# Moving the HGRN level sum to GpSimd as an add tree, with double-buffered masked scores, and splitting the projection step's wait into a rounded-weight part and a remainder part

A Trainium2 kernel in raw Bass, reviewed for correctness before it was run.

## The reference

~~~python
import jax, jax.numpy as jnp
from jax import lax
import numpy as np
D_MODEL = 4096
BATCH = 1
SEQ = 256
DEPTH = 1
CHUNK = 64
WINDOW = 128
WIN_CHUNKS = WINDOW // CHUNK
ATTN_HEAD_DIM = 128
ATTN_Q_HEADS = D_MODEL // 256
ATTN_KV_HEADS = ATTN_Q_HEADS // 4
ATTN_WIDTH = ATTN_Q_HEADS * ATTN_HEAD_DIM
KV_WIDTH = ATTN_KV_HEADS * ATTN_HEAD_DIM
HGRN_HEADS = D_MODEL // 256
HGRN_EXPAND = 128
HGRN_HEAD_V = 128
HGRN_WIDTH = HGRN_HEADS * HGRN_EXPAND
HGRN_V_WIDTH = HGRN_HEADS * HGRN_HEAD_V
SPLITS = (ATTN_WIDTH, KV_WIDTH, KV_WIDTH, ATTN_WIDTH,
          HGRN_WIDTH, HGRN_WIDTH, HGRN_V_WIDTH, HGRN_V_WIDTH,
          D_MODEL, D_MODEL)
N_IN = int(sum(SPLITS))
SPLIT_POINTS = tuple(int(p) for p in np.cumsum(SPLITS)[:-1])
EPS = 1e-6
kernel_name = "hybrid_swa_sink_hgrn2_gated_merge"
def rmsnorm(x, gain):
    xf = x.astype(jnp.float32)
    y = xf * lax.rsqrt(jnp.mean(xf * xf, axis=-1, keepdims=True) + EPS)
    return (y * gain.astype(jnp.float32)).astype(x.dtype)
def _band(t, n_chunks):
    parts = [jnp.pad(t, ((0, 0), (j, 0), (0, 0), (0, 0), (0, 0)))[:, :n_chunks]
             for j in range(WIN_CHUNKS - 1, -1, -1)]
    return jnp.concatenate(parts, axis=2)
def window_sink_attention(q, k, v, sinks):
    B, S, _ = q.shape
    n_chunks = S // CHUNK
    grp = ATTN_Q_HEADS // ATTN_KV_HEADS
    qc = q.reshape(B, n_chunks, CHUNK, ATTN_KV_HEADS, grp, ATTN_HEAD_DIM)
    kb = _band(k.reshape(B, n_chunks, CHUNK, ATTN_KV_HEADS, ATTN_HEAD_DIM), n_chunks)
    vb = _band(v.reshape(B, n_chunks, CHUNK, ATTN_KV_HEADS, ATTN_HEAD_DIM), n_chunks)
    scale = ATTN_HEAD_DIM ** -0.5
    scores = jnp.einsum('bnckgd,bnmkd->bnkgcm', qc, kb).astype(jnp.float32) * scale
    shift = jnp.repeat(jnp.arange(WIN_CHUNKS - 1, -1, -1), CHUNK)
    valid = (jnp.arange(n_chunks)[:, None] - shift[None, :]) >= 0
    scores = jnp.where(valid[None, :, None, None, None, :], scores, -jnp.inf)
    sink = sinks.astype(jnp.float32).reshape(1, 1, ATTN_KV_HEADS, grp, 1, 1)
    m = jnp.maximum(jnp.max(scores, axis=-1, keepdims=True), sink)
    p = jnp.exp(scores - m)
    p = p / (jnp.sum(p, axis=-1, keepdims=True) + jnp.exp(sink - m))
    o = jnp.einsum('bnkgcm,bnmkd->bnckgd', p.astype(v.dtype), vb)
    return o.reshape(B, S, ATTN_WIDTH)
def hgrn2_chunkwise(q, f, i, lb):
    B, S, _ = q.shape
    n_chunks = S // CHUNK
    qf = jax.nn.silu(q.astype(jnp.float32))
    fg = lb + (1.0 - lb) * jax.nn.sigmoid(f.astype(jnp.float32))
    kf = 1.0 - fg
    gf = jnp.log(fg)
    vf = i.astype(jnp.float32)
    def to_chunks(t, d):
        return t.reshape(B, n_chunks, CHUNK, HGRN_HEADS, d).transpose(1, 0, 3, 2, 4)
    causal = jnp.tril(jnp.ones((CHUNK, CHUNK), dtype=bool))
    def step(state, xs):
        qc, kc, gc, vc = xs
        G = jnp.cumsum(gc, axis=2)
        diff = G[:, :, :, None, :] - G[:, :, None, :, :]
        decay = jnp.exp(jnp.where(causal[:, :, None], diff, -jnp.inf))
        attn = jnp.einsum('bhtk,bhsk,bhtsk->bhts', qc, kc, decay)
        o = (jnp.einsum('bhts,bhsv->bhtv', attn, vc)
             + jnp.einsum('bhtk,bhkv->bhtv', qc * jnp.exp(G), state))
        G_last = G[:, :, -1:, :]
        state = (jnp.exp(G_last[:, :, 0, :])[..., None] * state
                 + jnp.einsum('bhsk,bhsv->bhkv', kc * jnp.exp(G_last - G), vc))
        return state, o
    s0 = jnp.zeros((B, HGRN_HEADS, HGRN_EXPAND, HGRN_HEAD_V), jnp.float32)
    _, o = lax.scan(step, s0, (to_chunks(qf, HGRN_EXPAND), to_chunks(kf, HGRN_EXPAND),
                               to_chunks(gf, HGRN_EXPAND), to_chunks(vf, HGRN_HEAD_V)))
    return o.transpose(1, 0, 3, 2, 4).reshape(B, S, HGRN_HEADS, HGRN_HEAD_V)
def setup_inputs(seed: int = 0) -> dict:
    key = jax.random.key(seed)
    ks = jax.random.split(key, 10)
    f32 = jnp.float32
    x = jax.random.normal(ks[0], (BATCH, SEQ, D_MODEL), f32)
    norm_gain = 1.0 + 0.02 * jax.random.normal(ks[1], (DEPTH, D_MODEL), f32)
    w_in = jax.random.normal(ks[2], (DEPTH, D_MODEL, N_IN), f32) * D_MODEL ** -0.5
    attn_sinks = 0.5 * jax.random.normal(ks[3], (DEPTH, ATTN_Q_HEADS), f32)
    lb_logits = jax.random.normal(ks[4], (DEPTH + 1, HGRN_WIDTH), f32)
    hgrn_norm_gain = 1.0 + 0.02 * jax.random.normal(ks[5], (DEPTH, HGRN_V_WIDTH), f32)
    w_up_attn = jax.random.normal(ks[6], (DEPTH, ATTN_WIDTH, D_MODEL), f32) * ATTN_WIDTH ** -0.5
    w_up_hgrn = jax.random.normal(ks[7], (DEPTH, HGRN_V_WIDTH, D_MODEL), f32) * HGRN_V_WIDTH ** -0.5
    w_out = jax.random.normal(ks[8], (DEPTH, D_MODEL, D_MODEL), f32) * D_MODEL ** -0.5
    final_norm_gain = 1.0 + 0.02 * jax.random.normal(ks[9], (D_MODEL,), f32)
    return {"x": x, "norm_gain": norm_gain, "w_in": w_in, "attn_sinks": attn_sinks,
            "lb_logits": lb_logits, "hgrn_norm_gain": hgrn_norm_gain,
            "w_up_attn": w_up_attn, "w_up_hgrn": w_up_hgrn, "w_out": w_out,
            "final_norm_gain": final_norm_gain}
def reference(x, norm_gain, w_in, attn_sinks, lb_logits, hgrn_norm_gain,
              w_up_attn, w_up_hgrn, w_out, final_norm_gain):
    B, S, _ = x.shape
    lower_bounds = jnp.cumsum(jax.nn.softmax(lb_logits.astype(jnp.float32), axis=0), axis=0)
    for l in range(DEPTH):
        h = rmsnorm(x, norm_gain[l])
        proj = jnp.einsum('bsd,dn->bsn', h, w_in[l])
        qa, ka, va, za, qb, fb, ib, zb, ga, gb = jnp.split(proj, SPLIT_POINTS, axis=-1)
        a = window_sink_attention(qa, ka, va, attn_sinks[l]) * jax.nn.silu(za)
        ob = hgrn2_chunkwise(qb, fb, ib, lower_bounds[l])
        ob = ob * lax.rsqrt(jnp.mean(ob * ob, axis=-1, keepdims=True) + EPS)
        ob = ob.reshape(B, S, HGRN_V_WIDTH) * hgrn_norm_gain[l].astype(jnp.float32)
        b = ob.astype(x.dtype) * jax.nn.silu(zb)
        y = (jax.nn.sigmoid(ga) * jnp.einsum('bsc,cd->bsd', a, w_up_attn[l])
             + jax.nn.sigmoid(gb) * jnp.einsum('bsc,cd->bsd', b, w_up_hgrn[l]))
        x = x + jnp.einsum('bsd,de->bse', y, w_out[l])
    return rmsnorm(x, final_norm_gain)
_drawn_inputs = setup_inputs
def setup_inputs(seed=0):
    import zlib
    import numpy as np
    out = dict(_drawn_inputs(seed))
    spreads = {}
    factors = {'norm_gain': 5.871, 'attn_sinks': 8.0, 'hgrn_norm_gain': 8.0, 'final_norm_gain': 2.81}
    for name, (base, spread) in spreads.items():
        noise = np.random.default_rng([zlib.crc32(name.encode()), seed]).standard_normal(out[name].shape)
        drawn = base * np.exp(spread * noise) if base else spread * noise
        out[name] = __import__('jax').numpy.asarray(drawn.astype(out[name].dtype))
    for name, factor in factors.items():
        out[name] = (out[name] * factor).astype(out[name].dtype)
    return out
~~~

## The kernel before

This version passed the check below.

Parts that the change does not touch are left out, as marked.

~~~python
from contextlib import ExitStack
import concourse.bass as bass
from concourse import mybir
P = 128
F32 = mybir.dt.float32
F32R = mybir.dt.float32r
ALU = mybir.AluOpType
ACT = mybir.ActivationFunctionType
AX = mybir.AxisListType
AX_X = AX.X
SEQ = 256
TT = SEQ // P
D = 4096
KT = D // P
HD = 128
HEADS = 16
KVH = 4
GH = 4
GROUPS = HEADS // GH
CHUNK = 64
CHUNKS = SEQ // CHUNK
BLK = GH * HD
WID = HEADS * HD
UT = WID // P
NB = D // BLK
EPS = 1e-6
SCALE = float(HD) ** -0.5
C_QA, C_KA, C_VA, C_ZA = 0, WID, WID + KVH * HD, WID + 2 * KVH * HD
C_QB = C_ZA + WID
C_FB, C_IB, C_ZB = C_QB + WID, C_QB + 2 * WID, C_QB + 3 * WID
C_GA = C_ZB + WID
C_GB = C_GA + D
HALVES = [P // 2 >> i for i in range(7)]
NL = len(HALVES)
INNER = range(1, NL - 1)
L_G = len(INNER)
L_END = L_G + 1
L_X = L_END + 1
SEEN = P + CHUNK
NEAR = P + P // 2
T_LEV = 0
T_DIAG = T_LEV + NL * P // 2
T_AM = T_DIAG + P
T_SCAN = T_AM + P + SEEN
T_ID = T_SCAN + SEQ
T_MEAN = T_ID + P
T_ALL = T_MEAN + P
X_CUTS = [0, 512, 1536, 2560, D]
SQ = 512
SQ_N = D // SQ
SQ_AT = [4 + 3 * i for i in range(SQ_N)]
FINAL = [0, BLK] + [D - BLK - i * 2 * BLK for i in (2, 1, 0)] + [D]
RING = 4
N_HG = GROUPS * 4 * KT
N_KV = N_HG + 2 * KT
N_AT = N_KV + GROUPS * 2 * KT
N_GATE = 2 * KT + 2 * UT
N_MERGE = N_AT + NB * N_GATE
Y_AT = [0, 2] + [GH * (j - 1) for j in range(2, NB)]
# ... lines 60 to 66 left out
def build(nc, x, norm_gain, w_in, attn_sinks, lb_logits, hgrn_norm_gain, w_up_attn, w_up_hgrn,
          w_out, final_norm_gain, tables, out):
    ctx = ExitStack()
    with ctx:
        def sb(name, shape, dt=F32):
            return ctx.enter_context(nc.sbuf_tensor(name, shape, dt))
        def sem(name):
            return ctx.enter_context(nc.semaphore(name))
# ... lines 75 to 89 left out
        sink = sb("sink", [P, HEADS])
        ssq = sb("ssq", [P, TT, NB])
        small = sb("small", [P, 16])
        sums = sb("sums", [P, TT, SQ_N])
        eps_t = sb("eps_t", [P, 1])
        def at(base, name, shape, dt=F32):
            n = 4
            for s in shape[1:]:
                n *= s
            return nc.alloc_sbuf_tensor_at(name, shape, dt, offset=base), base + n
        a_hi, b1 = at(region_base, "a_hi", [P, UT, SEQ], F32R)
        a_lo, b2 = at(b1, "a_lo", [P, UT, SEQ], F32R)
        b_hi, b3 = at(b2, "b_hi", [P, UT, SEQ], F32R)
        b_lo, _ = at(b3, "b_lo", [P, UT, SEQ], F32R)
        decay, q = at(region_base, "decay", [P, L_X + 1, SEQ])
        lev_m, q = at(q, "lev_m", [P, NL + 1, P])
        at_m, q = at(q, "at_m", [P, TT, P])
        fg, q = at(q, "fg", [P, SEQ])
        kf, q = at(q, "kf", [P, SEQ])
        gl, q = at(q, "gl", [P, SEQ])
        qn, q = at(q, "qn", [P, TT, NEAR])
        cross, q = at(q, "cross", [P, P])
        iv, q = at(q, "iv", [P, TT, HD])
        osq, q = at(q, "osq", [P, SEQ])
        rs, q = at(q, "rs", [P, SEQ])
        bb1, q = at(q, "bb1", [P, SEQ])
        bb2, q = at(q, "bb2", [P, SEQ])
        turn_h, q = at(q, "turn_h", [P, TT, BLK])
        assert q <= b2
        x_in, q = at(region_base, "x_in", [P, TT, D])
        vrow, q = at(q, "vrow", [80, P])
        lbw, q = at(q, "lbw", [P, 80])
        xr, q = at(region_base, "xr", [P, TT, D])
        fgain, q = at(q, "fgain", [P, D])
        sq_o, q = at(q, "sq_o", [P, BLK])
        proj, _ = at(proj_base, "proj", [P, NB, GH * SEQ])
        sq_x, q = at(proj_base, "sq_x", [P, SQ])
        sq_v, q = at(q, "sq_v", [P, SQ])
        q = proj_base + 4 * 4 * GH * SEQ
        s_sb, q = at(q, "s_sb", [P, P + SEQ])
        p_t, q = at(q, "p_t", [P, 3, P])
# ... lines 131 to 143 left out
        acc = ctx.enter_context(nc.psum_tensor("acc", [P, 2, 2 * BLK], F32))
        lev = ctx.enter_context(nc.psum_tensor("lev", [P, 2 * 512], F32))
        mis = ctx.enter_context(nc.psum_tensor("mis", [P, 512], F32))
        outp = ctx.enter_context(nc.psum_tensor("outp", [P, 512], F32))
# ... lines 148 to 151 left out
        tile0_done = sem("tile0_done")
        ident_in, tab_in, vec_in, sink_in = sem("ident_in"), sem("tab_in"), sem("vec_in"), sem("sink_in")
        x_landed = [sem(f"x_landed{i}") for i in range(len(X_CUTS) - 1)]
        eps_set = sem("eps_set")
        xsq, xsq_v = sem("xsq"), sem("xsq_v")
        xs_sum, xs_root, xs_rs = sem("xs_sum"), sem("xs_root"), sem("xs_rs")
        x_tr, h_hi_done, h_lo_done = sem("x_tr"), sem("h_hi_done"), sem("h_lo_done")
        vec_tr, vec_ready = sem("vec_tr"), sem("vec_ready")
        lb_chain, lb_exp, lb_ready = sem("lb_chain"), sem("lb_exp"), sem("lb_ready")
        sig_f_done = sem("sig_f_done")
        staged, turned = sem("staged"), sem("turned")
        silu_done, i_copied, kv_copied, qa_copied = sem("silu_done"), sem("i_copied"), sem("kv_copied"), sem("qa_copied")
        fg_done, kf_done, ln_done, g_done = sem("fg_done"), sem("kf_done"), sem("ln_done"), sem("g_done")
        dec_args, dec_done, dec_mul, iv_done = sem("dec_args"), sem("dec_done"), sem("dec_mul"), sem("iv_done")
        levels_done, cross_done, cross_copied = sem("levels_done"), sem("cross_done"), sem("cross_copied")
        ends_used, masked, att_done = sem("ends_used"), sem("masked"), sem("att_done")
        ho_done, osq_done, mean_done, root_done, rs_done = sem("ho_done"), sem("osq_done"), sem("mean_done"), sem("root_done"), sem("rs_done")
        bb1_done, bb2_done, b_hi_done, b_lo_done = sem("bb1_done"), sem("bb2_done"), sem("b_hi_done"), sem("b_lo_done")
        qvw_done, score_done, s_masked, mx_done, negm_done = sem("qvw_done"), sem("score_done"), sem("s_masked"), sem("mx_done"), sem("negm_done")
        unseen_zero = sem("unseen_zero")
        p_exp, den_done, rden_done, p_norm = sem("p_exp"), sem("den_done"), sem("rden_done"), sem("p_norm")
        p_tr, pt_copied, pv_done, aa_done, a_hi_done, a_lo_done = sem("p_tr"), sem("pt_copied"), sem("pv_done"), sem("aa_done"), sem("a_hi_done"), sem("a_lo_done")
        sig_a_done, sig_b_done, ya_done, yb_part, y_done = sem("sig_a_done"), sem("sig_b_done"), sem("ya_done"), sem("yb_part"), sem("y_done")
        y_turned, y_back = sem("y_turned"), sem("y_back")
        y_hi_done, y_lo_done = sem("y_hi_done"), sem("y_lo_done")
        xr_in = [sem("xr_in0"), sem("xr_in1")]
        res_done, rsq_done, gained = sem("res_done"), sem("rsq_done"), sem("gained")
        fs_sum, fs_root, fs_rs, stored = sem("fs_sum"), sem("fs_root"), sem("fs_rs"), sem("stored")
        fin_0, fin_1 = sem("fin_0"), sem("fin_1")
        ident = tab[:, T_ID:T_ID + P]
        x_rows = x.rearrange("b (t p) d -> p (b t) d", p=P)
# ... lines 183 to 187 left out
        g_view = decay[:, L_G, :]
        def level_scores(t, i):
            half = P // 2
            if i == 0:
# ... lines 192 to 196 left out
            return o.rearrange("p (c m) -> p c m", m=HALVES[i])
        def late_half(ap, i):
            return ap.rearrange("p (c two m) -> p c two m", two=2, m=HALVES[i])[:, :, 1, :]
        def near_scores(t):
            return lev[:, (t + 1) * 512 - NEAR:(t + 1) * 512]
        spots = [lev[:, 0:512], lev[:, 512:1024], mis[:, :], outp[:, :]]
# ... lines 203 to 214 left out
        def _(sp):
            sp.dma_start(vrow[0:32, :], norm_gain.rearrange("a (c p) -> (a c) p", p=P)).then_inc(vec_in, 16)
            sp.dma_start(tab[:, T_ID:], tables[:, T_ID:]).then_inc(ident_in, 16)
            def load_x(i):
                cols = slice(X_CUTS[i], X_CUTS[i + 1])
                sp.dma_start(x_in[:, :, cols], x_rows[:, :, cols]).then_inc(x_landed[i], 16)
            def load_steps(n, w, col, steps, first=0):
                with sp.Fori(0, steps // (2 * RING)) as c:
                    for r in range(RING):
                        sp.wait_ge(lo_ready, c * (2 * RING) + n(2 * r - 2 * RING + 2))
                        sp.dma_start(raw[:, r, :, :], w[:, bass.ds(c * (2 * RING) + (first + 2 * r), 2), bass.ds(col, BLK)]
                                     ).then_inc(w_landed[r], 16)
            def load_first(w, col):
                for r in range(RING):
                    load_x(r)
                    sp.dma_start(raw[:, r, :, :], w[:, 2 * r:2 * r + 2, bass.ds(col, BLK)]).then_inc(w_landed[r], 16)
                sp.dma_start(tab[:, 0:T_ID], tables[:, 0:T_ID]).then_inc(tab_in, 16)
                with sp.Fori(1, KT // (2 * RING)) as c:
                    for r in range(RING):
                        sp.wait_ge(lo_ready, c * (2 * RING) + (2 * r - 2 * RING + 2))
                        sp.dma_start(raw[:, r, :, :], w[:, bass.ds(c * (2 * RING) + 2 * r, 2), bass.ds(col, BLK)]
                                     ).then_inc(w_landed[r], 16)
# ... lines 237 to 252 left out
            fgain_rows = final_norm_gain.rearrange("(a d) -> a d", a=1).broadcast_to([P, D])
            def load_tail(n, par):
                cols = bass.ds(n * BLK, BLK)
                sp.dma_start(xr[:, :, cols], x_rows[:, :, cols]).then_inc(xr_in[par], 16)
                sp.dma_start(fgain[:, cols], fgain_rows[:, cols]).then_inc(xr_in[par], 16)
            load_steps(count(N_MERGE), w_out_r, 0, KT // 2)
            sp.wait_ge(pe_done, N_MERGE)
            load_tail(0, 0)
            load_steps(count(N_MERGE + KT // 2), w_out_r, 0, KT // 2, first=KT // 2)
            load_tail(1, 1)
            load_steps(count(N_MERGE + KT), w_out_r, BLK, KT)
            with sp.Fori(1, NB // 2) as m:
                for b in range(2):
                    load_tail(m * 2 + b, b)
                    load_steps(count(N_MERGE + b * KT, 2 * KT, m), w_out_r, m * (2 * BLK) + b * BLK, KT)
            for i in range(len(FINAL) - 1):
                cols = slice(FINAL[i], FINAL[i + 1])
                for t, fin in enumerate((fin_0, fin_1)):
                    sp.wait_ge(fin, i + 1)
                    sp.dma_start(out_rows[:, t, cols], xr[:, t, cols]).then_inc(stored, 16)
            sp.wait_ge(stored, (len(FINAL) - 1) * TT * 16)
        @block.tensor
        def _(pe):
            def step_t(n, k, par, r_hi, r_lo, kt, last, free):
                s = k % RING
                if kt == 0 and free is not None:
                    pe.wait_ge(*free)
                pe.wait_ge(lo_ready, n(k + 1))
                for c in range(GH):
                    o = acc[:, par, c * SEQ:(c + 1) * SEQ]
                    cols = slice(c * HD, (c + 1) * HD)
                    first = kt == 0 and c % 2 == 0
                    nc.tensor.matmul(o, w_hi[:, s, cols], r_hi[:, kt, :], start=first, stop=False)
                    nc.tensor.matmul(o, w_hi[:, s, cols], r_lo[:, kt, :], start=False, stop=False)
                    m = nc.tensor.matmul(o, w_lo[:, s, cols], r_hi[:, kt, :], start=False, stop=last and c % 2 == 1)
                m.then_inc(pe_done, 1)
            def step_r(n, k, par, l_hi, l_lo, kt, last, free, rows_done=None):
                s = k % RING
                if kt == 0 and free is not None:
                    pe.wait_ge(*free)
                pe.wait_ge(lo_ready, n(k + 1))
                for t in range(TT):
                    o = acc[:, par, t * BLK:(t + 1) * BLK]
                    tok = slice(t * P, (t + 1) * P)
                    nc.tensor.matmul(o, l_hi[:, kt, tok], w_hi[:, s, :], start=kt == 0, stop=False)
                    nc.tensor.matmul(o, l_lo[:, kt, tok], w_hi[:, s, :], start=False, stop=False)
                    m = nc.tensor.matmul(o, l_hi[:, kt, tok], w_lo[:, s, :], start=False, stop=last)
                    if last and t == 0 and rows_done is not None:
                        m.then_inc(rows_done, 1)
                m.then_inc(pe_done, 1)
            def turn(par, rows_sb, n_staged):
                pe.wait_ge(staged, n_staged)
                for t in range(TT):
                    for c in range(GH):
                        m = nc.tensor.transpose(acc[:, par, c * SEQ + t * P:c * SEQ + (t + 1) * P],
                                                rows_sb[:, t, c * P:(c + 1) * P], ident)
                m.then_inc(turned, 1)
            def levels(t):
                tok = slice(t * P, (t + 1) * P)
                for i in INNER:
                    nc.tensor.matmul(level_scores(t, i), decay[:, i - 1, tok], late_half(decay[:, i - 1, tok], i),
                                     start=True, stop=True)
                nc.tensor.matmul(near_scores(t), kf[:, tok], qn[:, t, :], start=True, stop=True).then_inc(levels_done, 1)
            def hgrn_side(k, hd):
                if k == 14:
                    pe.wait_ge(dec_mul, hd(1))
                    nc.tensor.matmul(outp[:, SEQ:SEQ + P], decay[:, L_X, 0:P], decay[:, L_X, P:SEQ],
                                     start=True, stop=True).then_inc(cross_done, 1)
# ... lines 321 to 326 left out
                if k == 22:
                    pe.wait_ge(iv_done, hd(1))
                    pe.wait_ge(cross_copied, hd(1))
                    pe.wait_ge(att_done, hd(0) * 2 + 2)
                    nc.tensor.matmul(outp[:, 0:P], iv[:, 0, :], at_m[:, 0, :], start=True, stop=True)
                    nc.tensor.matmul(outp[:, P:SEQ], iv[:, 1, :], at_m[:, 1, :], start=True, stop=False)
                    m = nc.tensor.matmul(outp[:, P:SEQ], iv[:, 0, :], cross[:, :], start=False, stop=True)
                    m.then_inc(ho_done, 1)
                if k == 24:
                    pe.wait_ge(osq_done, hd(1))
                    nc.tensor.matmul(mis[:, 0:SEQ], tab[:, T_MEAN:T_MEAN + P], osq[:, :],
                                     start=True, stop=True).then_inc(mean_done, 1)
            def attn_side(k, hd, g):
                if k == 1:
                    pe.wait_ge(qvw_done, hd(1))
                    keys = k_att[:, bass.ds(g, 1), :].rearrange("p one t -> p (one t)")
                    nc.tensor.matmul(lev[:, 0:P], qw[:, 0:P], keys[:, 0:P], start=True, stop=True)
                    nc.tensor.matmul(lev[:, P:P + SEEN], qw[:, P:SEQ], keys[:, SEQ - SEEN:], start=True, stop=True).then_inc(score_done, 1)
                if k == 8:
                    pe.wait_ge(unseen_zero, 1)
                    pe.wait_ge(p_norm, hd(1))
                    for i in range(3):
                        m = nc.tensor.transpose(mis[:, i * P:(i + 1) * P], s_sb[:, i * P:(i + 1) * P], ident)
                    m.then_inc(p_tr, 1)
                if k == 11:
                    pe.wait_ge(pt_copied, hd(1))
                    nc.tensor.matmul(outp[:, 0:P], vw[:, 0, :], p_t[:, 0, :], start=True, stop=True)
                    nc.tensor.matmul(outp[:, P:SEQ], vw[:, 0, :], p_t[:, 1, :], start=True, stop=False)
                    nc.tensor.matmul(outp[:, P:SEQ], vw[:, 1, :], p_t[:, 2, :], start=False, stop=True).then_inc(pv_done, 1)
            pe.wait_ge(vec_in, 48)
            pe.wait_ge(ident_in, 16)
            nc.tensor.transpose(outp[:, 0:80], vrow[0:80, :], ident[0:80, 0:80]).then_inc(vec_tr, 1)
            def input_pair(p):
                pe.wait_ge(x_landed[x_piece(2 * p * P)], 16)
                if p == 3:
                    pe.wait_ge(vec_ready, 1)
                if p >= 4:
                    pe.wait_ge(h_lo_done, p - 3)
                for i in range(2):
                    for t in range(TT):
# ... lines 367 to 370 left out
            def hgrn_group(n, g, hd, nt, side):
                before = [(i_copied, g), (silu_done, g * 2), (sig_f_done, g + 1), (silu_done, g * 2 + 1)]
                for b in range(4):
                    free = before[b] if side or b >= 2 else None
                    for k in range(KT):
                        kk = b * KT + k
                        if not side and b == 0 and k % 2 == 0:
                            pe.wait_ge(h_lo_done, k // 2 + 1)
                        step_r(n, kk, b % 2, h_hi, h_lo, k, k == KT - 1, free)
                        if k == 16 and (side or b) and b < 3:
# ... lines 381 to 451 left out
        def _(act):
# ... lines 453 to 576 left out
            for b in range(4):
                for k in range(KT):
                    round_step(n, b * KT + k)
                    if k == 12:
# ... lines 581 to 584 left out
                        elif b == 2:
                            act.wait_ge(pe_done, n(2 * KT))
                            scaled(v_att, 1, ACT.Copy).then_inc(kv_copied, 1)
                        else:
                            stage(turn_h, 0, n(3 * KT), ACT.Copy)
                    if k == 21:
                        if b == 0:
                            hgrn_turned(3, 1, 3 * GROUPS, last_set)
                        elif b == 1:
                            act.wait_ge(turned, 3 * GROUPS + 1)
                            nc.scalar.activation(k_att[:, :, :], acc[:, 0, :].rearrange("p (h t) -> p h t", h=GH), ACT.Copy).then_inc(kv_copied, 1)
                        elif b == 3:
                            act.wait_ge(turned, 3 * GROUPS + 2)
                            nc.scalar.activation(flat(0), acc[:, 0, :], ACT.Copy).then_inc(qa_copied, 1)
                    hgrn_side(k, lambda i, b=b: (GROUPS - 1) * GH + b + i, GROUPS, last_set, b)
            with hinted(act, GROUPS) as g:
# ... lines 601 to 603 left out
                for b in range(2):
                    for k in range(KT):
# ... lines 606 to 610 left out
                        if k == 12 and b == 0:
                            act.wait_ge(turned, nt(1))
                            nc.scalar.activation(flat(((g + 1) % 2) * 2 + 1), acc[:, 1, :], ACT.Copy).then_inc(silu_done, 1)
                        if k == 12 and b == 1:
                            act.wait_ge(turned, nt(2))
                            nc.scalar.activation(flat((g % 2) * 2), acc[:, 0, :], ACT.Copy).then_inc(qa_copied, 1)
                        attn_side(k % 16, lambda i, u=kk // 16: hd(u + i))
            def y_copy(j):
                act.wait_ge(y_turned, j + 1)
                nc.scalar.activation(flat(j), lev[:, :], ACT.Copy).then_inc(y_back, 1)
            def merge(n, j, side):
                for k in range(N_GATE):
# ... lines 623 to 625 left out
                    if side and k < 2 * KT:
# ... lines 627 to 630 left out
                        if k == 12:
                            act.wait_ge(turned, 5 * GROUPS + 1)
                            nc.scalar.activation(flat(((GROUPS - 1) % 2) * 2 + 1), acc[:, 1, :], ACT.Copy).then_inc(silu_done, 1)
                        attn_side(k % 16, lambda i: h0 + i)
                    if k == KT + 8:
                        act.wait_ge(pe_done, n(KT))
                        scaled(rows(j), 0, ACT.Sigmoid).then_inc(sig_a_done, 1)
                    if k == 2 * KT + 3:
                        act.wait_ge(pe_done, n(2 * KT))
                        scaled(sig_b, 1, ACT.Sigmoid).then_inc(sig_b_done, 1)
            merge(count(N_AT), 0, True)
            with hinted(act, NB) as j:
                merge(count(N_AT, N_GATE, j), j, False)
            def project(n, first, a):
                for b in range(2):
                    for k in range(KT):
# ... lines 647 to 659 left out
                                             accum_out=ssq[:, t, bass.ds(i, 1)])
                    m.then_inc(rsq_done, 1)
                    act.wait_ge(rsq_done, i * 2 + (t + 1))
            project(count(N_MERGE), True, count(0))
            with hinted(act, NB // 2) as m:
                project(count(N_MERGE, 2 * KT, m), False, count(0, 2, m))
            nc.scalar.activation(small[:, 6:7], eps_t[:, :], ACT.Sqrt)
            squares(NB - 1)
            act.wait_ge(fs_sum, 1)
            nc.scalar.activation(small[:, 2:4], small[:, 0:2], ACT.Sqrt, scale=1.0 / D, bias=eps_t[:, :]).then_inc(fs_root, 1)
            act.wait_ge(fs_rs, 1)
            act.wait_ge(gained, NB - 1)
            for i in range(len(FINAL) - 2):
                cols = slice(FINAL[i], FINAL[i + 1])
                nc.scalar.activation(xr[:, 1, cols], xr[:, 1, cols], ACT.Copy, scale=small[:, 5:6]).then_inc(fin_1, 1)
        @block.vector
        def _(dve):
            def rest_step(n, k):
                dve.wait_ge(hi_ready, n(k + 1))
                nc.vector.tensor_tensor(w_lo[:, k % RING, :], raw[:, (k // 2) % RING, k % 2, :],
                                        w_hi[:, k % RING, :].bitcast(F32), ALU.subtract).then_inc(lo_ready, 1)
            def hgrn_side(k, hd, f_count, z_count, slot, b):
                if k == 0:
                    dve.wait_ge(sig_f_done, f_count)
                    dve.wait_ge(lb_ready, 2)
                    f = heads(slot)[:, b, :]
                    nc.vector.tensor_scalar(fg[:, :], f, oml[:, bass.ds(hd(0), 1)], lb[:, bass.ds(hd(0), 1)], ALU.mult, ALU.add).then_inc(fg_done, 1)
                    dve.wait_ge(fg_done, hd(1))
                    nc.vector.tensor_scalar(kf[:, :], fg[:, :], -1.0, 1.0, ALU.mult, ALU.add).then_inc(kf_done, 1)
                if k == 3:
                    dve.wait_ge(ln_done, hd(1))
                    nc.vector.tensor_tensor_scan(g_view, tab[:, T_SCAN:T_SCAN + SEQ], gl[:, :], 0.0, ALU.mult, ALU.add).then_inc(g_done, 1)
                if k in (4, 5, 6):
                    if k == 4:
# ... lines 694 to 706 left out
                if k in (10, 11, 12, 13):
# ... lines 708 to 720 left out
                    if k == 12:
# ... lines 722 to 725 left out
                        nc.vector.tensor_tensor(decay[:, L_X, c2], g_view[:, c2], qh[:, c2], ALU.mult)
                        nc.vector.scalar_tensor_tensor(decay[:, L_X, c3], g_view[:, c3], g_view[:, 3 * CHUNK - 1:3 * CHUNK],
                                                       qh[:, c3], ALU.mult, ALU.mult).then_inc(ends_used, 1)
                        nc.vector.tensor_copy(qn[:, :, 0:P], qh.rearrange("p (t n) -> p t n", t=TT))
                    if k == 13:
                        odd = [v.rearrange("p (t c two) -> p t c two", t=TT, two=2)[:, :, :, 1] for v in (qh, fg[:, :])]
                        nc.vector.tensor_tensor(qn[:, :, P:NEAR], odd[0], odd[1], ALU.mult)
                        dve.wait_ge(ends_used, hd(1))
                        nc.vector.tensor_tensor(late_half(g_view, 0), late_half(g_view, 0), late_half(qh, 0), ALU.mult)
                        nc.vector.tensor_tensor(decay[:, L_END, :], decay[:, L_END, :], kf[:, :], ALU.mult).then_inc(dec_mul, 1)
                if k in (16, 20):
                    t = (k - 16) // 4
                    dve.wait_ge(levels_done, hd(0) * 2 + (t + 1))
                    for i in range(NL):
                        own = tab[:, T_LEV + i * P // 2:T_LEV + (i + 1) * P // 2].rearrange("p (c m) -> p c m", m=HALVES[i])
                        nc.vector.tensor_tensor(late_half(lev_m[:, i, :], i), level_scores(t, i), own, ALU.mult)
                    nc.vector.tensor_tensor(lev_m[:, NL, :], near_scores(t)[:, 0:P], tab[:, T_DIAG:T_DIAG + P],
                                            ALU.mult).then_inc(masked, 1)
                if k in (17, 21):
                    t = (k - 17) // 4
                    dve.wait_ge(masked, hd(0) * 2 + (t + 1))
                    nc.vector.tensor_reduce(at_m[:, t, :], lev_m[:, :, :].rearrange("p l t -> p t l"), AX_X, ALU.add).then_inc(att_done, 1)
                if k == 25:
                    dve.wait_ge(osq_done, hd(1))
                    dve.wait_ge(silu_done, z_count)
                    nc.vector.scalar_tensor_tensor(bb1[:, :], outp[:, 0:SEQ], vec[:, bass.ds(hd(64), 1)], heads(slot + 3)[:, b, :],
                                                   ALU.mult, ALU.mult).then_inc(bb1_done, 1)
                if k in (27, 28):
                    dve.wait_ge(root_done, hd(1))
                    tok = slice((k - 27) * P, (k - 26) * P)
                    nc.vector.reciprocal(rs[:, tok], rs[:, tok]).then_inc(rs_done, 1)
                if k == 29:
                    dve.wait_ge(rs_done, hd(0) * 2 + 2)
                    dve.wait_ge(bb1_done, hd(1))
                    nc.vector.tensor_tensor(bb2[:, :], bb1[:, :], rs[:, :], ALU.mult).then_inc(bb2_done, 1)
                if k == 31:
                    dve.wait_ge(b_hi_done, hd(1))
# ... lines 763 to 765 left out
            def attn_side(k, hd, z_count, zslot, b):
# ... lines 767 to 772 left out
                if k == 4:
                    dve.wait_ge(s_masked, hd(1))
                    nc.vector.reduce_max(mx[:, 0:1], s_sb[:, cuts[0]], AX_X)
                    nc.vector.reduce_max(mx[:, 1:2], s_sb[:, cuts[1]], AX_X).then_inc(mx_done, 1)
                    dve.wait_ge(mx_done, hd(1))
                    nc.vector.tensor_scalar(negm[:, 0:TT], mx[:, 0:TT], sink[:, bass.ds(hd(0), 1)], -1.0, ALU.max, ALU.mult
                                            ).then_inc(negm_done, 1)
                if k == 6:
                    dve.wait_ge(p_exp, hd(1))
                    nc.vector.tensor_tensor(den[:, 0:TT], rowsum[:, 0:TT], esink[:, 0:TT], ALU.add).then_inc(den_done, 1)
                    dve.wait_ge(den_done, hd(1))
                    nc.vector.reciprocal(rden[:, 0:TT], den[:, 0:TT]).then_inc(rden_done, 1)
                if k == 7:
                    dve.wait_ge(rden_done, hd(1))
                    nc.vector.tensor_scalar(s_sb[:, cuts[0]], s_sb[:, cuts[0]], rden[:, 0:1], None, ALU.mult)
                    nc.vector.tensor_scalar(s_sb[:, cuts[1]], s_sb[:, cuts[1]], rden[:, 1:2], None, ALU.mult).then_inc(p_norm, 1)
                if k == 13:
                    dve.wait_ge(pv_done, hd(1))
                    dve.wait_ge(silu_done, z_count)
                    nc.vector.tensor_tensor(aa[:, :], outp[:, 0:SEQ], heads(zslot)[:, b, :], ALU.mult).then_inc(aa_done, 1)
                if k == 15:
                    dve.wait_ge(a_hi_done, hd(1))
# ... lines 795 to 818 left out
            def lower_bound(k):
# ... lines 820 to 827 left out
                if k == 8:
                    dve.wait_ge(lb_exp, 1)
                    nc.vector.tensor_tensor(lbw[:, 48:64], lbw[:, 0:16], lbw[:, 16:32], ALU.add).then_inc(lb_chain, 1)
                    dve.wait_ge(lb_chain, 3)
                    nc.vector.reciprocal(lbw[:, 64:80], lbw[:, 48:64]).then_inc(lb_chain, 1)
                    dve.wait_ge(lb_chain, 4)
                    nc.vector.tensor_tensor(lb[:, :], lbw[:, 0:16], lbw[:, 64:80], ALU.mult).then_inc(lb_ready, 1)
                    dve.wait_ge(lb_ready, 1)
                    nc.vector.tensor_scalar(oml[:, :], lb[:, :], -1.0, 1.0, ALU.mult, ALU.add).then_inc(lb_ready, 1)
            def hgrn_group(n, hd, g, prev_slot, side):
                for b in range(4):
                    for k in range(KT):
                        if not side and b == 0 and k % 2 == 0 and k // 2 + 1 < KT // 2:
                            input_pair(k // 2 + 1)
                        if not side and b == 0:
# ... lines 843 to 845 left out
                                x_squares(SQ_AT.index(k))
                            if k == KT - 4:
                                dve.wait_ge(xsq, SQ_N)
                                dve.wait_ge(xsq_v, SQ_N)
                                for t in range(TT):
                                    nc.vector.tensor_reduce(small[:, 4 + t:5 + t], sums[:, t, :], AX_X, ALU.add).then_inc(xs_sum, 1)
                            if k == KT - 1:
                                dve.wait_ge(xs_root, 1)
                                nc.vector.reciprocal(small[:, 8:10], small[:, 6:8]).then_inc(xs_rs, 1)
                        else:
                            rest_step(n, b * KT + k)
                        if not side and b == 1:
                            lower_bound(k)
                        if not side and b == 1 and k == 0:
                            dve.wait_ge(h_lo_done, KT // 2)
                            nc.vector.memset(lev_m[:, :, :], 0.0)
                        if side:
                            hgrn_side(k, lambda i, b=b: hd(b + i), g, g * 2, prev_slot, b)
            hgrn_group(count(0), None, 0, 4, False)
            with hinted(dve, GROUPS) as g:
                hgrn_group(count(0, 4 * KT, g), count(-GH, GH, g), g, ((g + 1) % 2) * 4, True)
            last_set = ((GROUPS - 1) % 2) * 4
            n = count(N_HG)
            for b in range(4):
                for k in range(KT):
                    rest_step(n, b * KT + k)
                    hgrn_side(k, lambda i, b=b: (GROUPS - 1) * GH + b + i, GROUPS, 2 * GROUPS, last_set, b)
            nc.vector.memset(s_sb[:, P:P + SEQ - SEEN], 0.0).then_inc(unseen_zero, 1)
            with hinted(dve, GROUPS) as g:
                n = count(N_KV, 2 * KT, g)
                hd = count(-GH, GH, g)
# ... lines 877 to 881 left out
            def merge(n, j, side):
                for k in range(N_GATE):
# ... lines 884 to 889 left out
                    if k == 2 * KT + UT + 3:
                        dve.wait_ge(pe_done, n(2 * KT + UT))
                        dve.wait_ge(sig_a_done, j + 1)
                        nc.vector.tensor_tensor(flat(j), flat(j), acc[:, 0, :], ALU.mult).then_inc(ya_done, 1)
            def add_b(j, n_end):
                dve.wait_ge(pe_done, n_end)
                dve.wait_ge(sig_b_done, j + 1)
                sb_flat = sig_b[:, :, :].rearrange("p t n -> p (t n)")
                nc.vector.tensor_tensor(sb_flat, sb_flat, acc[:, 1, :], ALU.mult).then_inc(yb_part, 1)
                dve.wait_ge(yb_part, j + 1)
                dve.wait_ge(ya_done, j + 1)
                nc.vector.tensor_tensor(y_row[:, :, :].rearrange("p t n -> p (t n)"), flat(j), sb_flat, ALU.add).then_inc(y_done, 1)
            merge(count(N_AT), 0, True)
            with hinted(dve, NB) as j:
                merge(count(N_AT, N_GATE, j), j, False)
            def residual(i, par, n_end):
                cols = bass.ds(i * BLK, BLK)
                for t in range(TT):
                    if t == 0:
                        dve.wait_ge(tile0_done, i + 1)
                    else:
                        dve.wait_ge(pe_done, n_end)
                    nc.vector.tensor_tensor(xr[:, t, cols], xr[:, t, cols], acc[:, par, t * BLK:(t + 1) * BLK], ALU.add
                                            ).then_inc(res_done, 1)
            def apply_gain(i):
                dve.wait_ge(rsq_done, i * 2 + 2)
                cols = bass.ds(i * BLK, BLK)
                gv = fgain[:, cols].unsqueeze(1).broadcast_to([P, TT, BLK])
                nc.vector.tensor_tensor(xr[:, :, cols], xr[:, :, cols], gv, ALU.mult).then_inc(gained, 1)
            def project(n, first, a):
                for b in range(2):
                    for k in range(KT):
# ... lines 922 to 940 left out
            dve.wait_ge(rsq_done, 2 * NB)
            nc.vector.tensor_reduce(small[:, 0:2], ssq[:, :, :], AX_X, ALU.add).then_inc(fs_sum, 1)
            dve.wait_ge(fs_root, 1)
            nc.vector.reciprocal(small[:, 4:6], small[:, 2:4]).then_inc(fs_rs, 1)
            dve.wait_ge(gained, NB - 1)
            dve.wait_ge(fs_rs, 1)
            for i in range(len(FINAL) - 2):
                cols = slice(FINAL[i], FINAL[i + 1])
                nc.vector.tensor_scalar(xr[:, 0, cols], xr[:, 0, cols], small[:, 4:5], None, ALU.mult).then_inc(fin_0, 1)
            last = slice(D - BLK, D)
            for t, fin in enumerate((fin_0, fin_1)):
# ... lines 952 to 955 left out
_INS = ["x", "norm_gain", "w_in", "attn_sinks", "lb_logits", "hgrn_norm_gain", "w_up_attn", "w_up_hgrn",
# ... lines 957 to 975 left out
def kernel(**inputs):
# ... lines 977 to 982 left out
    for name in _INS:
        a = _np.ascontiguousarray(inputs[name])
        arrays[f"in_{name}_dram"] = a
        args.append(nc.dram_tensor(f"in_{name}_dram", a.shape, _mybir.dt.from_np(a.dtype), kind="ExternalInput").ap())
    arrays["tables_dram"] = constant_tables(_np)
    args.append(nc.dram_tensor("tables_dram", (P, T_ALL), _mybir.dt.float32, kind="ExternalInput").ap())
    args.append(nc.dram_tensor("out_0_dram", (1, SEQ, D), _mybir.dt.float32, kind="ExternalOutput").ap())
# ... lines 990 to 993 left out
~~~

## The change

The change takes the eight-term reduction of masked level scores off the Vector engine and runs it on the idle GpSimd engine as a three-stage pairwise add. `lev_m` gets one copy per token tile so that masking of the second tile can overlap the sum of the first. The scratch buffer `part` shares the bytes of `bb1` and `bb2`, which are live at other times. On the tensor engine, `step_r` starts the four matmuls that need only `w_hi` as soon as `hi_ready` arrives, and waits for `lo_ready` only before the two `w_lo` matmuls; the unused `step_t` is dropped.

~~~diff
--- before.py
+++ after.py
@@ -101,9 +101,9 @@
         a_lo, b2 = at(b1, "a_lo", [P, UT, SEQ], F32R)
         b_hi, b3 = at(b2, "b_hi", [P, UT, SEQ], F32R)
         b_lo, _ = at(b3, "b_lo", [P, UT, SEQ], F32R)
         decay, q = at(region_base, "decay", [P, L_X + 1, SEQ])
-        lev_m, q = at(q, "lev_m", [P, NL + 1, P])
+        lev_m, q = at(q, "lev_m", [P, TT, NL + 1, P])
         at_m, q = at(q, "at_m", [P, TT, P])
         fg, q = at(q, "fg", [P, SEQ])
         kf, q = at(q, "kf", [P, SEQ])
         gl, q = at(q, "gl", [P, SEQ])
@@ -111,8 +111,9 @@
         cross, q = at(q, "cross", [P, P])
         iv, q = at(q, "iv", [P, TT, HD])
         osq, q = at(q, "osq", [P, SEQ])
         rs, q = at(q, "rs", [P, SEQ])
+        part, _ = at(q, "part", [P, 4, P])
         bb1, q = at(q, "bb1", [P, SEQ])
         bb2, q = at(q, "bb2", [P, SEQ])
         turn_h, q = at(q, "turn_h", [P, TT, BLK])
         assert q <= b2
@@ -163,9 +164,9 @@
         silu_done, i_copied, kv_copied, qa_copied = sem("silu_done"), sem("i_copied"), sem("kv_copied"), sem("qa_copied")
         fg_done, kf_done, ln_done, g_done = sem("fg_done"), sem("kf_done"), sem("ln_done"), sem("g_done")
         dec_args, dec_done, dec_mul, iv_done = sem("dec_args"), sem("dec_done"), sem("dec_mul"), sem("iv_done")
         levels_done, cross_done, cross_copied = sem("levels_done"), sem("cross_done"), sem("cross_copied")
-        ends_used, masked, att_done = sem("ends_used"), sem("masked"), sem("att_done")
+        ends_used, masked, att_done, half_sum = sem("ends_used"), sem("masked"), sem("att_done"), sem("half_sum")
         ho_done, osq_done, mean_done, root_done, rs_done = sem("ho_done"), sem("osq_done"), sem("mean_done"), sem("root_done"), sem("rs_done")
         bb1_done, bb2_done, b_hi_done, b_lo_done = sem("bb1_done"), sem("bb2_done"), sem("b_hi_done"), sem("b_lo_done")
         qvw_done, score_done, s_masked, mx_done, negm_done = sem("qvw_done"), sem("score_done"), sem("s_masked"), sem("mx_done"), sem("negm_done")
         unseen_zero = sem("unseen_zero")
@@ -272,31 +273,19 @@
                     sp.dma_start(out_rows[:, t, cols], xr[:, t, cols]).then_inc(stored, 16)
             sp.wait_ge(stored, (len(FINAL) - 1) * TT * 16)
         @block.tensor
         def _(pe):
-            def step_t(n, k, par, r_hi, r_lo, kt, last, free):
-                s = k % RING
-                if kt == 0 and free is not None:
-                    pe.wait_ge(*free)
-                pe.wait_ge(lo_ready, n(k + 1))
-                for c in range(GH):
-                    o = acc[:, par, c * SEQ:(c + 1) * SEQ]
-                    cols = slice(c * HD, (c + 1) * HD)
-                    first = kt == 0 and c % 2 == 0
-                    nc.tensor.matmul(o, w_hi[:, s, cols], r_hi[:, kt, :], start=first, stop=False)
-                    nc.tensor.matmul(o, w_hi[:, s, cols], r_lo[:, kt, :], start=False, stop=False)
-                    m = nc.tensor.matmul(o, w_lo[:, s, cols], r_hi[:, kt, :], start=False, stop=last and c % 2 == 1)
-                m.then_inc(pe_done, 1)
             def step_r(n, k, par, l_hi, l_lo, kt, last, free, rows_done=None):
                 s = k % RING
                 if kt == 0 and free is not None:
                     pe.wait_ge(*free)
-                pe.wait_ge(lo_ready, n(k + 1))
-                for t in range(TT):
-                    o = acc[:, par, t * BLK:(t + 1) * BLK]
-                    tok = slice(t * P, (t + 1) * P)
+                outs = [(acc[:, par, t * BLK:(t + 1) * BLK], slice(t * P, (t + 1) * P)) for t in range(TT)]
+                pe.wait_ge(hi_ready, n(k + 1))
+                for o, tok in outs:
                     nc.tensor.matmul(o, l_hi[:, kt, tok], w_hi[:, s, :], start=kt == 0, stop=False)
                     nc.tensor.matmul(o, l_lo[:, kt, tok], w_hi[:, s, :], start=False, stop=False)
+                pe.wait_ge(lo_ready, n(k + 1))
+                for t, (o, tok) in enumerate(outs):
                     m = nc.tensor.matmul(o, l_hi[:, kt, tok], w_lo[:, s, :], start=False, stop=last)
                     if last and t == 0 and rows_done is not None:
                         m.then_inc(rows_done, 1)
                 m.then_inc(pe_done, 1)
@@ -671,8 +660,21 @@
             act.wait_ge(gained, NB - 1)
             for i in range(len(FINAL) - 2):
                 cols = slice(FINAL[i], FINAL[i + 1])
                 nc.scalar.activation(xr[:, 1, cols], xr[:, 1, cols], ACT.Copy, scale=small[:, 5:6]).then_inc(fin_1, 1)
+        @block.gpsimd
+        def _(pool):
+            with pool.Fori(0, HEADS) as h:
+                for t in range(TT):
+                    pool.wait_ge(masked, h * 2 + (t + 1))
+                    for step, n in enumerate((4, 2)):
+                        if step:
+                            pool.wait_ge(half_sum, h * 4 + (t * 2 + step))
+                        terms = part if step else lev_m[:, t, :, :]
+                        nc.gpsimd.tensor_tensor(part[:, 0:n, :], terms[:, 0:n, :], terms[:, n:2 * n, :], ALU.add
+                                                ).then_inc(half_sum, 1)
+                    pool.wait_ge(half_sum, h * 4 + (t * 2 + 2))
+                    nc.gpsimd.tensor_tensor(at_m[:, t, :], part[:, 0, :], part[:, 1, :], ALU.add).then_inc(att_done, 1)
         @block.vector
         def _(dve):
             def rest_step(n, k):
                 dve.wait_ge(hi_ready, n(k + 1))
@@ -737,15 +739,11 @@
                     t = (k - 16) // 4
                     dve.wait_ge(levels_done, hd(0) * 2 + (t + 1))
                     for i in range(NL):
                         own = tab[:, T_LEV + i * P // 2:T_LEV + (i + 1) * P // 2].rearrange("p (c m) -> p c m", m=HALVES[i])
-                        nc.vector.tensor_tensor(late_half(lev_m[:, i, :], i), level_scores(t, i), own, ALU.mult)
-                    nc.vector.tensor_tensor(lev_m[:, NL, :], near_scores(t)[:, 0:P], tab[:, T_DIAG:T_DIAG + P],
+                        nc.vector.tensor_tensor(late_half(lev_m[:, t, i, :], i), level_scores(t, i), own, ALU.mult)
+                    nc.vector.tensor_tensor(lev_m[:, t, NL, :], near_scores(t)[:, 0:P], tab[:, T_DIAG:T_DIAG + P],
                                             ALU.mult).then_inc(masked, 1)
-                if k in (17, 21):
-                    t = (k - 17) // 4
-                    dve.wait_ge(masked, hd(0) * 2 + (t + 1))
-                    nc.vector.tensor_reduce(at_m[:, t, :], lev_m[:, :, :].rearrange("p l t -> p t l"), AX_X, ALU.add).then_inc(att_done, 1)
                 if k == 25:
                     dve.wait_ge(osq_done, hd(1))
                     dve.wait_ge(silu_done, z_count)
                     nc.vector.scalar_tensor_tensor(bb1[:, :], outp[:, 0:SEQ], vec[:, bass.ds(hd(64), 1)], heads(slot + 3)[:, b, :],
@@ -857,9 +855,9 @@
                         if not side and b == 1:
                             lower_bound(k)
                         if not side and b == 1 and k == 0:
                             dve.wait_ge(h_lo_done, KT // 2)
-                            nc.vector.memset(lev_m[:, :, :], 0.0)
+                            nc.vector.memset(lev_m[:, :, :, :], 0.0)
                         if side:
                             hgrn_side(k, lambda i, b=b: hd(b + i), g, g * 2, prev_slot, b)
             hgrn_group(count(0), None, 0, 4, False)
             with hinted(dve, GROUPS) as g:
~~~

## The check

The check is the build for the chip, then a run in the instruction-level simulator with its race detector on. The run must end, and the outputs must be finite and agree with the reference within bounds. The ways it can end:

A. it passes
B. a data race: two accesses to the same memory (SBUF, PSUM or DRAM) that nothing orders, a PSUM bank conflict among them
C. a semaphore race: a wait that different increments can meet, or an increment or clear that is not ordered with a wait and can change what the wait sees
D. deadlock or hang: instructions wait on each other for ever, whether the build finds the cycle, the simulator stops, or the run times out
E. NaN or inf turns up in an output or on the way
F. wrong values: finite, but they differ from the reference by more than the check allows
G. a read of memory that was never written or still holds another tile's data, or an access out of bounds
H. the build refuses the kernel: no space, an operand or instruction that the hardware rules do not allow, or a check of the builder such as low-precision accumulation
I. the chip stops the program with an error

## The review, before the run

**`part` over `bb1`/`bb2`.** `part, _ = at(q, "part", [P, 4, P])` does not advance `q`. Its 2048 bytes are therefore exactly `bb1` plus `bb2`, and `turn_h` starts right after them.
- Pool reads before the `bb1` write: the last add increments `att_done`. PE waits for `hd(0) * 2 + 2` at k 22 and increments `ho_done`. ACT's square follows, and the Vector engine waits for `osq_done` at k 25 before it writes `bb1`.
- `bb2` reads before the next head's `part` write: the Vector engine waits for `b_hi_done` at k 31 and finishes `b_lo`. Only at k 16 of the next head does it increment `masked`, which Pool waits for.

Both directions are closed.

**Space.** In bytes per partition:
- `decay` 8192, `lev_m` 8192, `at_m` 1024, `fg`/`kf`/`gl` 3072
- `qn` 1536, `cross` 512, `iv` 1024, `osq`/`rs` 2048
- `bb1`/`bb2` 2048, `turn_h` 4096

The total is 31744 against 32768, so `assert q <= b2` holds. A separate `part` would not fit.

**Semaphore counts.** `masked` rises twice per head, 32 in all, and Pool waits for `h * 2 + (t + 1)` over 16 heads. `half_sum` rises four times per head. Step 1 waits for `h*4 + t*2 + 1` and the last add for `h*4 + t*2 + 2`, both exact. `att_done` still rises twice per head, now from Pool alone. Pool depends only on `masked`, so no wait cycle appears.

**`lev_m`.** The memset covers the whole four-dimensional buffer, so the early halves read as zero. It now reaches twice as far into `x_in`, but it follows `h_lo_done` 16, `xsq` and `xsq_v`, so every reader of `x_in` has finished. The next head's mask writes follow the `osq_done` chain, hence Pool's reads. The two tiles use disjoint halves.

**`at_m`.** PE's read for head h precedes `ho_done`, then `osq_done`, then the next `masked`, so Pool cannot overwrite it early.

**Overlay by `a_hi`/`a_lo` and `xr`.** Those writes follow the last head's `ho_done` chain, so Pool has finished with the region.

**Pool operands.** All are fp32 SBUF tiles of shape [P, n, 128]. The in-place stage writes the same addresses it reads. The pairwise order changes only fp32 rounding.

**`step_r`.** Each `o` is 512 fp32 columns, one bank per t, so interleaving the two groups cannot clear the other's bits. `start` is still on each bank's first matmul. `rows_done` is on the last matmul of t = 0 and `pe_done` on that of t = 1. `w_hi` reuse still follows `pe_done`, and PE waits for `lo_ready` before the last matmuls, so the Vector engine's read of `w_hi` is covered too.

The four early matmuls no longer inherit the Vector engine's progress through their own step's `lo_ready`. They need explicit waits only for those Vector reads of `acc` (`ya_done`, `yb_part`, `res_done`) and those writes of `h_lo`, `a_lo`, `b_lo` and `y_lo` that PE's earlier waits, `lo_ready` of the previous steps included, do not already cover. The calls in merge and project are not shown. The `free` argument, the explicit `before` list and the existence of `h_lo_done`, `a_lo_done`, `b_lo_done` and `y_lo_done` suggest those waits are there.

**`step_t`.** Every projection visible goes through `step_r`, so the removal looks safe.

**Least trusted place.** The last add of t = 0 reads `part[:, 0]` and `part[:, 1]`. The first add of t = 1 overwrites `part[:, 0:4]` after waiting only for `masked`, not for `att_done`. This is a write after read on one engine. Each Q7 core serves the same 16 partitions of every instruction and takes instructions in order, so it reads before it overwrites. The Trainium skill's GPSIMD Engine Reference warns only of reading partitions that a different core wrote, which does not happen here. A strict detector could still object, and the existing `ends_used` wait looks like a guard for the same kind of hazard on the Vector engine.

Chances: A 0.61, B 0.28, C 0.01, D 0.03, E 0.01, F 0.02, G 0.01, H 0.02, I 0.01.

Forecast: A

## The result

The version failed with a data race.

~~~text
RaceCondition: Single-core race (core 0)
WRITE(part_64) without proper synchronization with prior op READ(part_64) which is Pool instruction #8, but this WRITE is only synchronized with Pool instructions through #7.
Prior Instruction I-12593 :  PL TensorTensor wait:S[half_sum]>=R[Pool_tmp_12590] out=[dt.float32@at_m_55_set:[[256, 128], [1, 128]]] in=[dt.float32@part_64_set:[[512, 128], [1, 128]], dt.float32@part_64_set+128:[[512, 128], [1, 128]]] op=AluOpType.add  update:S[att_done]++1
Current Instruction I-12597 :  PL TensorTensor wait:S[masked]>=R[Pool_tmp_12594] out=[dt.float32@part_64_set:[[512, 128], [1, 512]]] in=[dt.float32@lev_m_54_set+1024:[[2048, 128], [1, 512]], dt.float32@lev_m_54_set+1536:[[2048, 128], [1, 512]]] op=AluOpType.add  update:S[half_sum]++1
~~~

## The repair

A later version passed the same check. Against the failing version:

~~~diff
--- before.py
+++ after.py
@@ -660,18 +660,20 @@
             act.wait_ge(gained, NB - 1)
             for i in range(len(FINAL) - 2):
                 cols = slice(FINAL[i], FINAL[i + 1])
                 nc.scalar.activation(xr[:, 1, cols], xr[:, 1, cols], ACT.Copy, scale=small[:, 5:6]).then_inc(fin_1, 1)
         @block.gpsimd
         def _(pool):
             with pool.Fori(0, HEADS) as h:
                 for t in range(TT):
                     pool.wait_ge(masked, h * 2 + (t + 1))
+                    if t:
+                        pool.wait_ge(att_done, h * 2 + t)
                     for step, n in enumerate((4, 2)):
                         if step:
                             pool.wait_ge(half_sum, h * 4 + (t * 2 + step))
                         terms = part if step else lev_m[:, t, :, :]
                         nc.gpsimd.tensor_tensor(part[:, 0:n, :], terms[:, 0:n, :], terms[:, n:2 * n, :], ALU.add
                                                 ).then_inc(half_sum, 1)
                     pool.wait_ge(half_sum, h * 4 + (t * 2 + 2))
                     nc.gpsimd.tensor_tensor(at_m[:, t, :], part[:, 0, :], part[:, 1, :], ALU.add).then_inc(att_done, 1)
         @block.vector
~~~

## Why

**The fault.** Both tiles of a head use one scratch buffer, `part`, and no semaphore wait orders the first tile's last read of it before the second tile's first write. Within one trip of `pool.Fori(0, HEADS)` the Pool stream is:

- t = 0: wait `masked` ≥ 2h + 1. Add 1 writes `part[:, 0:4]` (`half_sum` becomes 4h + 1). Wait for 4h + 1. Add 2 writes `part[:, 0:2]` (4h + 2). Wait for 4h + 2. Add 3 reads `part[:, 0]` and `part[:, 1]`, writes `at_m[:, 0]` and increments `att_done`.
- t = 1: wait `masked` ≥ 2h + 2. Add 1 writes `part[:, 0:4]`.

Before that second write, the latest `half_sum` value awaited is 4h + 2. It proves that add 2 of t = 0 is complete and says nothing about add 3. Add 3 signals only `att_done`, and Pool waits on that nowhere.

The `masked` wait does not help. The Vector engine raises it for t = 1 after `levels_done` and the mask multiplies. Since `lev_m` now has one copy per tile, that masking need not wait for the sum of tile 0, and no printed wait makes it.

**The message.** The operands identify both instructions. The prior one reads `part_64_set` and `part_64_set+128` and writes `at_m` at offset 0, so it is add 3 of t = 0. The current one reads `lev_m_54_set+1024` and `+1536`. One tile of `lev_m` holds 8 × 128 = 1024 elements, so this is add 1 of t = 1, writing 512 elements of `part`. "only synchronized with Pool instructions through #7" against a read at #8 fits a wait that covers add 2 but not add 3.

**The repair.** `pool.wait_ge(att_done, h * 2 + t)` under `if t:` makes t = 1 wait for 2h + 1. In the printed code only Pool's add 3 increments `att_done`, twice per head, so that value means add 3 of tile 0 of this head has completed. This is a real ordering edge, not a silenced check. It cannot hang, because the increment belongs to an earlier instruction in the same stream.

t = 0 needs no such wait. The next head's `masked` already follows this head's sums through `att_done`, PE's k 22 wait, `ho_done` and `osq_done` (the step from `ho_done` to `osq_done` is not in the printed lines). The repaired version passed without an extra wait there.

**Left as they were.** The split waits in `step_r`, the removal of `step_t`, the placement of `part` over `bb1`/`bb2`, the larger `lev_m` and its memset are all unchanged in the version that passed.

**Not settled.** The message names no head; the same pair exists in each of the 16 trips. The old kernel reused one `lev_m` on the Vector engine, with the reduce at k 17 and the next masks at k 20, and passed. Which edge ordered that pair is not visible in the printed lines.

## On a chip

Probably only the checker objects, though this was not run on a chip. The Trainium skill's GPSIMD Engine Reference says core k serves the same 16 partitions of every Pool instruction and starts the next one after finishing its share of the last; its stale-data warning concerns partitions that a different core wrote. Here the read and the overwrite of each partition of `part` fall to the same core, so harm is unlikely by inference, but the page gives no guarantee for an unsynchronised write after read.

## The review in hindsight

The review found the exact pair: "The first add of t = 1 overwrites `part[:, 0:4]` after waiting only for `masked`, not for `att_done`." It then chose A with B at 0.28.

The step that went wrong was resting the forecast on "Each Q7 core serves the same 16 partitions of every instruction and takes instructions in order, so it reads before it overwrites." That argues about the chip, while the check is the simulator's race detector. The review allowed that "A strict detector could still object", yet its forecast leaned on program order on one engine counting as ordering there.

The code spoke against it. In the version that passed, the Vector engine reads `g_view` in the instruction that increments `ends_used`, and it executes `dve.wait_ge(ends_used, hd(1))` before its own in-place write to `g_view`. The review noticed that guard and gave it too little weight. The new Pool loop itself waits on `half_sum` between its own adds, so its stream is written as though program order does not suffice, at least for a read after a write. With no wait between add 3 of t = 0 and add 1 of t = 1, B was the reading to prefer.

## What to carry to other kernels

When a loop on one engine reuses a scratch buffer, look for a wait on the last reader before the first writer of the next trip. The race detector did not accept program order on Pool as that edge. A counter raised by the intermediate steps says nothing about a later step that raises another semaphore: check which semaphore the final reader signals, and whether the next writer waits on it. When a change double-buffers the input of a stage, check that the stage's own scratch did not lose an ordering that the single buffer might have given.
